# A change to a kernel

A Trainium2 kernel in raw Bass. Each change is traced through the code before it is run; then its result is given, and at the end why.

## The inputs

From the reference program:

~~~python
D_MODEL = 1024
BATCH = 1
SEQ = 512
DEPTH = 1
GRID_W = 64
CTX_LEN = 256
DA_HEADS = 4
DA_HEAD_DIM = 64
DA_V_DIM = 2 * DA_HEAD_DIM
DA_WIDTH = DA_HEADS * DA_V_DIM
HG_HEADS = 4
HG_HEAD_DIM = 128
HG_WIDTH = HG_HEADS * HG_HEAD_DIM
MIX_WIDTH = DA_WIDTH + HG_WIDTH
IN_WIDTH = 3 * DA_WIDTH + 5 * HG_WIDTH
SPLITS = (DA_WIDTH, 2 * DA_WIDTH, 3 * DA_WIDTH, 3 * DA_WIDTH + HG_WIDTH,
          3 * DA_WIDTH + 2 * HG_WIDTH, 3 * DA_WIDTH + 3 * HG_WIDTH, 3 * DA_WIDTH + 4 * HG_WIDTH)
CTX_KV_END = 3 * DA_WIDTH + 3 * HG_WIDTH
CTX_SPLITS = (DA_WIDTH, 2 * DA_WIDTH, 2 * DA_WIDTH + HG_WIDTH, 2 * DA_WIDTH + 2 * HG_WIDTH)
CHUNK = 64
Q_BLOCK = 128
N_EXPERTS = 16
CAPACITY_FACTOR = 2
EXPERT_FF = 1024
ROPE_THETA = 10000.0
NORM_EPS = 1e-6
N_MIXERS = 3
N_LAYERS_A = len(range(0, DEPTH, N_MIXERS))
N_LAYERS_B = len(range(1, DEPTH, N_MIXERS))
N_LAYERS_C = len(range(2, DEPTH, N_MIXERS))
RMS_EPS = 1e-6
D_FF = 4 * D_MODEL
CONV_W = 4
GDN_DK = 128
GDN_DV = 128
def setup_inputs(seed=0):
    out = dict(first_inputs(seed))
    for name, value in second_inputs(seed + 1).items():
        if name != "x":
            out[name + "_2"] = value
    return out
def setup_inputs(seed=0):
    import zlib
    import numpy as np
    out = dict(_drawn_inputs(seed))
    spreads = {}
    factors = {'norm_post_ffn': 3.047,
     'norm_mix_g_2': 3.326,
     'norm_mlp_g_2': 11.962,
     'gdn_o_norm_g_2': 18.12,
     'final_norm_g_2': 7.689}
    for name, (base, spread) in spreads.items():
        noise = np.random.default_rng([zlib.crc32(name.encode()), seed]).standard_normal(out[name].shape)
        drawn = base * np.exp(spread * noise) if base else spread * noise
        out[name] = jnp.asarray(drawn.astype(out[name].dtype))
    for name, factor in factors.items():
        out[name] = (out[name] * factor).astype(out[name].dtype)
    return out
~~~

## The kernel

This version passes the check below. Parts that the changes do not touch are left out, as marked.

~~~python
import math
import numpy as np
import concourse.bass as bass
import concourse.mybir as mybir
F32 = mybir.dt.float32
F32R = mybir.dt.float32r
U8 = mybir.dt.uint8
ALU = mybir.AluOpType
ACT = mybir.ActivationFunctionType
AX = mybir.AxisListType
P = 128
D = 1024
KD = D // P
T = 512
TC = 256
TT = T // P
CT = TC // P
TA = T + TC
AT = TA // P
COLS = 512
# ... lines 21 to 37 left out
S_ADA, S_IN, S_REST, S_OUT, S_EXP, S_GIN, S_GOUT, S_MLP, S_END = 0, 4, 12, 20, 22, 118, 126, 128, 144
RING = 4
IN_ORDER = (2, 0, 1, 3, 4, 5, 6, 7)
def shape_constants():
    i = np.arange(P)
    ident = np.eye(P, dtype=np.float32)
# ... lines 44 to 50 left out
    after = (i[:, None] > i[None, :]).astype(np.float32)
# ... lines 52 to 66 left out
    half = P // 2
    both = (up + low)[:half, :-1, :half]
# ... lines 69 to 76 left out
def allocate(nc):
# ... lines 78 to 81 left out
    m.ring = place("ring", [P, RING, KD, COLS], 0)
    m.table = place("table", [P, TABLE], 64 * KB)
    m.ident = m.table[:, 0:P]
    m.rot = m.table[:, P:2 * P]
    m.upto = m.table[:, 2 * P:3 * P]
    m.after = m.table[:, 3 * P:4 * P]
# ... lines 88 to 115 left out
    def arena(name, shape, kb, dtype=F32):
        size = int(np.prod(shape[1:])) * (1 if dtype == U8 else 4)
        assert kb * KB + size <= 122 * KB + 0, name
        return place(name, shape, work + int(kb * KB), dtype)
    def scratch(name, shape, kb, dtype=F32):
        return place(name, shape, kb * KB, dtype)
    def small(name, shape, at, dtype=F32):
        return place(name, shape, gates + at, dtype)
    m.arena, m.scratch, m.small = arena, scratch, small
    m.bank = nc.alloc_psum_tensor("bank", [P, 8, COLS], F32)
    return m
def slab_source(I, s):
    def cut(w, n, r=0):
        return w[r * D:(r + 1) * D, n * COLS:(n + 1) * COLS].rearrange("(k p) n -> p k n", p=P)
    if s < S_IN:
        return I["w_ada"][0, 2 * P * s:2 * P * (s + 1), 0:2 * D].rearrange("(k p) n -> p k n", p=P)
    if s < S_REST:
        return cut(I["w_in"][0], IN_ORDER[s - S_IN])
    if s < S_OUT:
        return I["w_ada"][0, P * (s - S_REST):P * (s - S_REST + 1), 2 * D:6 * D]
    if s < S_EXP:
        return cut(I["w_out"][0], s - S_OUT)
    if s < S_GIN:
        name, e, r = EXPERT_SLABS[s - S_EXP]
        w = I[{"g": "w_gate", "u": "w_up", "d": "w_down"}[name]]
        return w[0, e, r * COLS:(r + 1) * COLS, :].rearrange("(p k) n -> p k n", p=P)
    if s < S_GOUT:
        return cut(I["gdn_w_in_2"][0], s - S_GIN)
    if s < S_MLP:
        return cut(I["gdn_w_out_2"][0], s - S_GOUT)
    r, n = divmod(s - S_MLP, 4)
# ... lines 147 to 160 stand in the diff
    return max((r for r in range(s) if slot_of(r) == slot_of(s)), default=None)
def stream(eng, m, I, first, last, freed=None):
    for s in range(first, last):
        if freed is not None and slab_before(s) is not None:
            eng.wait_ge(*freed(slab_before(s)))
        eng.dma_start(slab_tile(m, s), slab_source(I, s)).then_inc(m.slab_loaded[slot_of(s)], 16)
def slab_wait(eng, m, s):
    eng.wait_ge(m.slab_loaded[slot_of(s)], 16 * loads_of(s))
def slab_part(m, s, i, by_rows):
    w = m.ring[:, slot_of(s)]
    return w[:, 2 * i:2 * i + 2, :] if by_rows else w[:, :, i * P:(i + 1) * P]
def split_buffers(m, tag, places):
    return [[m.arena(f"{tag}_{n}{b}", [P, KD * P], kb + off, F32R) for n, off in (("hi", 0), ("lo", 4))]
            for b, kb in enumerate(places)]
def shaped(part, by_rows):
    return part[:, :].rearrange("p (k n) -> p k n", n=COLS if by_rows else P)
def product3(pe, out, a, b, start, stop):
    for i, (x, y) in enumerate(((a[0], b[0]), (a[0], b[1]), (a[1], b[0]))):
        mm = pe.matmul(out, x, y, start=(start and i == 0), stop=(stop and i == 2))
# ... lines 180 to 187 left out
def modulation(nc, m, I):
# ... lines 189 to 198 left out
    bank = m.bank
    rows_in = m.sem("rows_in")
    table_in = m.sem("table_in")
    m.first_part = [m.sem(f"in_first_part{i}") for i in range(3)] + [m.slab_loaded[slot_of(S_IN)]]
# ... lines 203 to 217 left out
    with nc.Block() as block:
        @block.sync
        def _(sp):
# ... lines 221 to 233 left out
            for i in range(4):
                sp.dma_start(slab_tile(m, S_IN)[:, 2 * i:2 * i + 2, :], slab_source(I, S_IN)[:, 2 * i:2 * i + 2, :]).then_inc(m.first_part[i], 16)
# ... lines 236 to 242 left out
        def _(pe):
            def turn(k):
                if k >= 2:
                    pe.wait_ge(lat_out, k - 1)
                    pe.wait_ge(ctx_out, k - 1)
                b = 4 + 2 * (k % 2)
                for t in range(AT):
                    if k == 0:
                        pe.wait_ge(xn_ready, t + 1)
                    o = bank[:, b + 1, t * P:(t + 1) * P] if t < CT else bank[:, b, (t - CT) * P:(t - CT + 1) * P]
                    mm = pe.transpose(o, xn[:, t, k * P:(k + 1) * P], m.ident)
                mm.then_inc(turned, 1)
# ... lines 255 to 257 left out
            pe.transpose(bank[:, 0, V_CONV:V_ALL], conv_rows[:, :], m.ident[0:CONV_W * 24, 0:CONV_W * 24]).then_inc(vecs_turned, 1)
            pe.wait_ge(silu_ready, 1)
            for s in range(S_IN):
                slab_wait(pe, m, s)
# ... lines 262 to 275 left out
        def _(act):
# ... lines 277 to 286 left out
            for k in range(KD):
                act.wait_ge(turned, k + 1)
                act.activation(m.hT[:, k, 0:TC], bank[:, 5 + 2 * (k % 2), 0:TC], ACT.Copy).then_inc(ctx_out, 1)
# ... lines 290 to 316 left out
def project_in(nc, m, I):
    bank = m.bank
# ... lines 319 to 321 left out
    NB = len(bufs)
# ... lines 323 to 350 left out
    w_hi, w_lo = m.sem("in_w_hi_ready"), m.sem("in_w_lo_ready")
# ... lines 352 to 388 left out
    with nc.Block() as block:
# ... lines 390 to 396 left out
        def _(pe):
# ... lines 398 to 403 left out
            for q, (s, i, by_rows, made) in enumerate(quarters):
                pe.wait_ge(w_lo, q + 1)
                hi, lo = [shaped(b, by_rows) for b in bufs[q % NB]]
# ... lines 407 to 439 left out
        def _(act):
            def leading(q):
                s, i, by_rows, _ = quarters[q]
                if s > S_IN:
                    slab_wait(act, m, s)
                elif i < 3:
                    act.wait_ge(m.first_part[i], 16)
                else:
                    slab_wait(act, m, s)
# ... lines 449 to 452 left out
                act.activation(shaped(bufs[q % NB][0], by_rows), slab_part(m, s, i, by_rows), ACT.Copy).then_inc(w_hi, 1)
            for k in range(KD):
# ... lines 455 to 459 left out
                act.activation(h[0][:, k, lat], m.hT[:, k, lat], ACT.Copy).then_inc(h_hi, 1)
                act.wait_ge(c_mod, k + 1)
                act.activation(h[0][:, k, ctx], m.hT[:, k, ctx], ACT.Copy).then_inc(c_hi, 1)
            for q in range(NQ):
# ... lines 464 to 471 left out
                for u in quarters[q][3] if completes(q) else []:
# ... lines 473 to 479 left out
                    elif by_act(u):
                        act.wait_ge(product, u + 1)
                        act.activation(dst, bank[:, bank_of[u], 0:n], ACT.Sigmoid if kinds[u] == "forget" else ACT.Copy).then_inc(act_out, 1)
        @block.vector
        def _(dve):
            def rest(q):
                s, i, by_rows, _ = quarters[q]
                dve.wait_ge(w_hi, q + 1)
                hi, lo = [shaped(b, by_rows) for b in bufs[q % NB]]
                dve.tensor_tensor(lo, slab_part(m, s, i, by_rows), hi, ALU.subtract).then_inc(w_lo, 1)
# ... lines 490 to 497 left out
            def sum_lambdas():
# ... lines 499 to 503 left out
                dve.tensor_tensor(diff[:, :], m.vecs[:, V_LB:V_LB + 8], m.vecs[:, V_LB + 8:V_LB + 16], ALU.subtract).then_inc(diff_ready, 1)
            def bounds():
                dve.wait_ge(lam_exp, 1)
                dve.tensor_tensor(m.neg_lam[:, :], le[:, 3:4], le[:, 2:3], ALU.subtract).then_inc(lam_step, 1)
# ... lines 508 to 517 left out
            for k in range(KD):
# ... lines 519 to 521 left out
                dve.tensor_tensor(h[1][:, k, lat], m.hT[:, k, lat], h[0][:, k, lat], ALU.subtract).then_inc(h_lo, 1)
                dve.wait_ge(c_hi, k + 1)
                dve.tensor_tensor(h[1][:, k, ctx], m.hT[:, k, ctx], h[0][:, k, ctx], ALU.subtract).then_inc(c_lo, 1)
# ... lines 525 to 548 left out
def attention(nc, m, I):
    bank, q, k, v, out = m.bank, m.proj["qT"], m.proj["kT"], m.proj["v"], m.mix_da
# ... lines 551 to 575 left out
    with nc.Block() as block:
# ... lines 577 to 580 left out
        def _(pe):
            def turn(w):
                pe.wait_ge(diff_ready, w + 1)
                if w:
                    pe.wait_ge(diffT_ready, 2 * w)
                if w >= 2:
                    pe.wait_ge(pv_out, w - 1)
                for i, (b, first, count) in enumerate(HALVES):
                    for j in range(count):
                        mm = pe.transpose(bank[:, b, j * P:(j + 1) * P], a[:, w % 2, (first + j) * P:(first + j + 1) * P], m.ident)
                    mm.then_inc(turned, 1)
# ... lines 592 to 624 left out
        def _(act):
# ... lines 626 to 631 left out
            for n in range(N + 2):
# ... lines 633 to 635 left out
                if 1 <= n <= N:
                    w = n - 1
                    for i, (b, first, count) in enumerate(HALVES):
                        act.wait_ge(turned, 2 * w + i + 1)
                        act.activation(aT[:, w % 2, first * P:(first + count) * P], bank[:, b, 0:count * P], ACT.Copy).then_inc(diffT_ready, 1)
# ... lines 641 to 643 left out
                if n >= 2:
# ... lines 645 to 647 left out
                    act.activation(out[:, t, h * P:(h + 1) * P], pv, ACT.Copy, scale=ri[:, w, 0:1]).then_inc(pv_out, 1)
# ... lines 649 to 673 left out
def recurrence(nc, m, I):
    bank, q, hv = m.bank, m.proj["hqT"], m.proj["hv"]
    z = (m.proj["zf"], m.proj["zb"])
    kl, qr, S = m.kl, m.qr, m.states
    nL = len(LEVELS)
    H = HEADS
# ... lines 680 to 682 left out
    late = [m.arena(f"hg_late{d}", [P, H * TA // 8], 118 + 1.5 * d) for d in range(2)]
# ... lines 684 to 693 left out
    orders = ([0, 1, 2, 3, 4], [1, 0, 5, 4, 3])
# ... lines 695 to 893 left out
def norm_steps(m, tag, x, xn, st, gate=None, gated=None, weight=None, quarters=False):
    bank = m.bank
    n = Shared()
    n.ready, n.squared, n.rooted, n.inverse, n.gated, n.added = [
        m.sem(f"{tag}_{s}") for s in ("ready", "squared", "rooted", "inverse", "gated", "added")]
# ... lines 899 to 953 left out
    def turn(pe, t):
        pe.wait_ge(n.scaled, t + 1)
        if weight is None:
            pe.wait_ge(n.scaled_act, t + 1)
        for k in range(KD):
            mm = pe.transpose(bank[:, 2 * t + k // 4, (k % 4) * P:(k % 4 + 1) * P], xn[:, t, k * P:(k + 1) * P], m.ident)
            if k % 4 == 3:
                mm.then_inc(n.turned, 1)
    n.act_first, n.act_second, n.dve_gate, n.dve_add, n.dve_second, n.turn = act_first, act_second, dve_gate, dve_add, dve_second, turn
    return n
def split_steps(m, tag, turned, parts):
    bank = m.bank
# ... lines 966 to 981 left out
AHEAD = 4
def ahead_product(pe, m, u, w, h, cols):
    for k in range(KD):
        mm = product3(pe, m.bank[:, u, cols], (w[0][:, k, :], w[1][:, k, :]), (h[0][:, k, cols], h[1][:, k, cols]),
                      k == 0, k == KD - 1)
    return mm
def mix_and_project(nc, m, I):
    bank, hv, hg, da = m.bank, m.proj["hv"], m.proj["hg"], m.mix_da
# ... lines 990 to 1002 left out
    w_hi = m.scratch("out_w_hi", [P, 2, KD, COLS], 32, F32R)
    w_lo = m.scratch("out_w_lo", [P, 2, KD, COLS], 0, F32R)
# ... lines 1005 to 1025 left out
    def turned_half(t, i):
        return bank[:, turn_bank[t] + i, :].rearrange("p (k n) -> p k n", n=P)
    with nc.Block() as block:
# ... lines 1029 to 1051 left out
        def _(pe):
# ... lines 1053 to 1063 left out
            def product_hi(t, half):
                out = bank[:, 2 * t + half, :]
                cols = slice(t * P, (t + 1) * P)
                pe.wait_ge(mix_hi, 2 * t + 2)
                pe.wait_ge(w_hi_out, 2 * half + 2)
                for k in range(KD):
                    pe.matmul(out, m.mixT[:, k, cols], w_hi[:, half, k, :], start=(k == 0), stop=False)
                pe.wait_ge(mix_lo, 2 * t + 2)
                for k in range(KD):
                    pe.matmul(out, a_lo[:, t % 2, k, :], w_hi[:, half, k, :], start=False, stop=False)
            def product_lo(t, half):
                out = bank[:, 2 * t + half, :]
                cols = slice(t * P, (t + 1) * P)
                pe.wait_ge(w_lo_out, 2 * half + 2)
                for k in range(KD):
                    mm = pe.matmul(out, m.mixT[:, k, cols], weight_lo(half)[:, k, :], start=False, stop=(k == KD - 1))
                mm.then_inc(n.ready, 1)
# ... lines 1081 to 1140 left out
        def _(act):
# ... lines 1142 to 1153 left out
            def take(t):
                act.wait_ge(n.turned, 2 * t + 1)
                if t == 0:
                    act.wait_ge(a2_ready, 1)
                for k in range(4):
                    ins = act.activation(m.h2T[:, k, t * P:(t + 1) * P], bank[:, 2 * t, k * P:(k + 1) * P], ACT.Identity,
                                         scale=m.a2[:, k:k + 1], bias=m.mod[:, 16 + k, 0:1])
                ins.then_inc(h_act, 1)
# ... lines 1162 to 1203 left out
        def _(dve):
            def rest(half, g):
                dve.wait_ge(w_hi_out, 2 * half + g + 1)
                dve.scalar_tensor_tensor(out=weight_lo(half)[:, 4 * g:4 * g + 4, :], in0=weight(half, g), scalar=m.mix_w[:, 4 * g:4 * g + 1],
                                         in1=w_hi[:, half, 4 * g:4 * g + 4, :], op0=ALU.mult, op1=ALU.subtract).then_inc(w_lo_out, 1)
# ... lines 1209 to 1213 left out
            def take(t):
                dve.wait_ge(n.turned, 2 * t + 2)
                for k in range(4, KD):
                    ins = dve.tensor_scalar(m.h2T[:, k, t * P:(t + 1) * P], bank[:, 2 * t + 1, (k - 4) * P:(k - 3) * P],
                                            m.a2[:, k:k + 1], m.mod[:, 16 + k, 0:1], ALU.mult, ALU.add)
                ins.then_inc(h_dve, 1)
# ... lines 1220 to 1278 left out
def route(nc, m, I):
    bank = m.bank
    E = EXPERTS
# ... lines 1282 to 1298 left out
    with nc.Block() as block:
# ... lines 1300 to 1320 left out
        def _(dve):
            link = chain(dve, step)
            dve.memset(ones[:, :], 1.0)
            raw = bank[:, 0, 0:TT * E].rearrange("p (t e) -> p t e", e=E)
# ... lines 1325 to 1340 left out
def output_norms(m, done):
    bank, x, xn = m.bank, m.x, m.xn3
# ... lines 1343 to 1355 left out
    w_hi, w_lo = m.sem("gdn_ahead_hi"), m.sem("gdn_ahead_lo")
# ... lines 1357 to 1360 left out
        for half in range(2):
# ... lines 1362 to 1364 left out
    def rest(dve, q):
        hi, lo = [shaped(b, False) for b in m.gdn_ahead[q]]
        dve.wait_ge(w_hi, q + 1)
        dve.tensor_tensor(lo, slab_part(m, S_GIN, q, False), hi, ALU.subtract).then_inc(w_lo, 1)
# ... lines 1369 to 1444 left out
def experts(nc, m, I):
    bank = m.bank
    H = CAP
# ... lines 1448 to 1479 left out
    with nc.Block() as block:
# ... lines 1481 to 1609 left out
        def _(dve):
# ... lines 1611 to 1637 left out
            for e in range(EXPERTS + 1):
# ... lines 1639 to 1655 left out
                if e:
                    i, r = divmod(e - 1, 2)
                    for half in range(2):
                        dst = slice(r * H, (r + 1) * H), slice(half * COLS, (half + 1) * COLS)
                        dve.wait_ge(y_hi, 2 * (e - 1) + half + 1)
                        dve.tensor_tensor(m.y[1][dst], bank[half * H:(half + 1) * H, 7, :], m.y[0][dst], ALU.subtract).then_inc(y_lo, 1)
            tail.vector(dve)
def gdn_project(nc, m, I):
    bank = m.bank
# ... lines 1665 to 1667 left out
    NB = len(bufs)
    late = slice(T // 2, T)
# ... lines 1670 to 1678 left out
    w_hi, w_lo = m.sem("gdn_w_hi_ready"), m.sem("gdn_w_lo_ready")
# ... lines 1680 to 1688 left out
    with nc.Block() as block:
# ... lines 1690 to 1699 left out
        def _(pe):
            def both(k, cols):
                return h[0][:, k, cols], h[1][:, k, cols]
            for q in range(AHEAD):
                ahead_product(pe, m, q, [shaped(b, False) for b in m.gdn_ahead[q]], h, late).then_inc(used, 1)
# ... lines 1705 to 1711 left out
            for q in range(AHEAD, QKV):
                hi, lo = [shaped(b, False) for b in bufs[q % NB]]
                pe.wait_ge(w_lo, q + 1 - AHEAD)
# ... lines 1715 to 1728 left out
            for q in range(QKV, NQ):
                n, i = divmod(q - QKV, 4)
                hi, lo = [shaped(b, True) for b in bufs[q % NB]]
                pe.wait_ge(w_lo, q + 1 - AHEAD)
# ... lines 1733 to 1743 left out
        def _(dve):
            def rest(q):
                by_rows = q >= QKV
                dve.wait_ge(w_hi, q + 1 - AHEAD)
                hi, lo = [shaped(b, by_rows) for b in bufs[q % NB]]
                dve.tensor_tensor(lo, slab_part(m, S_GIN + q // 4, q % 4, by_rows), hi, ALU.subtract).then_inc(w_lo, 1)
            dve.tensor_reduce(fold[:, :], m.ident.rearrange("p (g n) -> p n g", g=4)[:, 0:2 * GH, :], AX.X, ALU.add).then_inc(fold_ready, 1)
# ... lines 1751 to 1785 left out
        def _(act):
            def leading(q):
                slab_wait(act, m, S_GIN + q // 4)
                if q >= AHEAD + NB:
                    act.wait_ge(used, q - NB + 1)
                act.activation(shaped(bufs[q % NB][0], q >= QKV), slab_part(m, S_GIN + q // 4, q % 4, q >= QKV),
                               ACT.Copy).then_inc(w_hi, 1)
# ... lines 1793 to 1795 left out
            for u in range(QKV):
                if u + NB >= AHEAD + NB:
                    leading(u + NB)
                if u == AHEAD - 1:
                    act.wait_ge(parts_ready, 1)
                    act.activation(partial[:, :], bank[:, 7, :], ACT.Copy).then_inc(parts_out, 1)
                if u == AHEAD:
                    act.wait_ge(folded, 1)
                    act.activation(m.rates[:, :, :], bank[:, 6, 0:TT * 2 * GH].rearrange("p (t n) -> p t n", t=TT), ACT.Copy).then_inc(rates_out, 1)
# ... lines 1805 to 1819 left out
            for n in range(2):
                for t in range(TT):
# ... lines 1822 to 1825 left out
                    act.activation(m.gate[:, t, n * COLS:(n + 1) * COLS], bank[:, 4 * n + t, :], ACT.Copy).then_inc(gate_out, 1)
# ... lines 1827 to 1832 left out
def gdn_pairs(nc, m, I):
    bank = m.bank
# ... lines 1835 to 1872 left out
    done = m.sem("pair_done")
# ... lines 1874 to 1883 left out
    with nc.Block() as block:
# ... lines 1885 to 1908 left out
        def _(pe):
            def turn(n):
                kind, h = flat[n]
                if n >= 2:
                    prior = flat[n - 2][0]
                    if prior in (K, Q):
                        pe.wait_ge(squared, count((K, Q), n - 1))
                    if prior == K:
                        pe.wait_ge(k_out, count((K,), n - 1))
                    if prior == V:
                        pe.wait_ge(v_out, count((V,), n - 1))
                    if prior == G:
                        pe.wait_ge(g_exp, 1)
                if kind == G:
                    for t in range(TT):
                        for i, tri in enumerate((m.upto, m.after, m.ones[:, :])):
                            at = (3 * t + i) * GH
                            mm = pe.matmul(bank[:, 6 + n % 2, at:at + GH], tri, m.g[:, t, :], start=True, stop=True)
                    mm.then_inc(g_sums, 1)
                    return
                for t in range(TT):
                    mm = pe.transpose(unit_bank(n)[:, t, :], m.qkvT[:, first_row[kind] + h, t * P:(t + 1) * P], m.ident)
                mm.then_inc(turned, 1)
# ... lines 1932 to 1957 left out
        def _(act):
            def take(n):
                kind, h = flat[n]
                if kind == V:
                    return
                if kind == G:
                    act.wait_ge(g_sums, 1)
                    act.activation(m.decays[:, :, :, :], bank[:, 6 + n % 2, 0:3 * TT * GH].rearrange("p (t s n) -> p s t n", t=TT, s=3),
                                   ACT.Exp).then_inc(g_exp, 1)
                    return
                act.wait_ge(turned, count((K, Q, V), n + 1))
                u = count((K, Q), n)
                if u >= 2:
                    act.wait_ge(summed, u - 1)
                act.activation(sq[:, u % 2, :], bank[:, 6 + n % 2, :], ACT.Square).then_inc(squared, 1)
                if kind == K:
                    act.activation(tokens(m.ktok, h), unit_bank(n), ACT.Copy).then_inc(k_out, 1)
            for n in range(place(1)):
                take(n)
            for p in range(NP):
                o = 2 * (p % 2)
                act.wait_ge(d_ready, p + 1)
                if p >= 2:
                    act.wait_ge(done, p - 1)
# ... lines 1982 to 1987 left out
                act.activation(eT[:, p % 2, :], bank[:, o + 1, :], ACT.Copy).then_inc(eT_ready, 1)
# ... lines 1989 to 1994 left out
        def _(dve):
            link = chain(dve, step)
            def take(n):
                kind, h = flat[n]
                if kind == G:
                    return
                if kind == V:
                    dve.wait_ge(turned, count((K, Q, V), n + 1))
                    dve.tensor_tensor(tokens(m.vtok, h), unit_bank(n),
                                      beta_len[:, :, h:h + 1].to_broadcast([P, TT, P]), ALU.mult).then_inc(v_out, 1)
                    return
                u = count((K, Q), n)
                dve.wait_ge(squared, u + 1)
                dve.tensor_reduce(ss[:, 0 if kind == K else 1, :, h:h + 1], sq[:, u % 2, :].rearrange("p (t x) -> p t x", t=TT),
                                  AX.X, ALU.add).then_inc(summed, 1)
# ... lines 2010 to 2022 left out
            for p in range(NP):
# ... lines 2024 to 2039 left out
                dve.tensor_tensor(neg, neg, ee[:, p % 2, :], ALU.mult).then_inc(done, 1)
# ... lines 2041 to 2050 left out
def gdn_inverse(nc, m, I):
    bank = m.bank
# ... lines 2053 to 2059 left out
    ident, upper = m.inv_ident, m.inv_upper
# ... lines 2061 to 2066 left out
    NB = 2 * TT
# ... lines 2068 to 2080 left out
    with nc.Block() as block:
# ... lines 2082 to 2085 left out
        def _(pool):
# ... lines 2087 to 2094 left out
            for t in range(TT):
                pool.wait_ge(sig, t + 1)
                pool.tensor_tensor(m.gate[:, t, :], m.gate[:, t, :], sg[:, :], ALU.mult).then_inc(gated, 1)
# ... lines 2098 to 2101 left out
        def _(pe):
# ... lines 2103 to 2133 left out
            def turn(r):
                l, c = rounds[r]
                pe.wait_ge(merged, r + 1)
                if r >= 2:
                    pe.wait_ge(lower_out, r - 1)
                for g in range(G):
                    mm = pe.transpose(bank[:, 6 + r % 2, g * P:(g + 1) * P], upper[:, c, g].rearrange("p s n -> p (s n)"), m.ident)
                mm.then_inc(lower_ready, 1)
# ... lines 2142 to 2155 left out
        def _(act):
            def take_lower(r):
# ... lines 2158 to 2161 left out
                act.activation(lower[:, c].rearrange("p g d n -> p (g d n)"), bank[:, 6 + r % 2, :], ACT.Copy).then_inc(lower_out, 1)
            def take_x(r):
# ... lines 2164 to 2167 left out
                if l < last:
                    act.activation(X[:, r % 2].rearrange("p d g n -> p d (g n)"), bank[:, 2 * (r % 2):2 * (r % 2) + 2, 0:G * B], ACT.Copy).then_inc(x_out, 1)
                else:
                    act.activation(X[:, r % 2, 1], x_bank(r, 1), ACT.Copy).then_inc(x_out, 1)
# ... lines 2172 to 2174 left out
            for r in range(TT, N + 1):
# ... lines 2176 to 2182 left out
                if at == 1 and t < TT:
                    if t:
                        act.wait_ge(gated, t)
                    act.activation(sg[:, :], m.gate[:, t, :], ACT.Sigmoid).then_inc(sig, 1)
            act.wait_ge(zero_set, 1)
            act.wait_ge(merged, N - TT)
            for d in range(2):
                act.activation(invT[half(d), :, :, half(d)].rearrange("p c h n -> p (c h) n"),
                               upper[half(d)].rearrange("p c g s n -> p (c g s) n"), ACT.Copy)
        @block.vector
        def _(dve):
            dve.wait_ge(masks_set, 2)
            for r, (l, c) in enumerate(rounds):
# ... lines 2196 to 2198 left out
                        dve.wait_ge(lower_ready, r - TT + 1)
                    dve.copy_predicated(upper[:, c].rearrange("p g s n -> p s g n"),
                                        masks[:, l].unsqueeze(1).unsqueeze(1).to_broadcast([P, 2, G, B]),
                                        bank[:, delta_base(r):delta_base(r) + 2, 0:G * B].rearrange("p s (g n) -> p s g n", g=G)).then_inc(merged, 1)
# ... lines 2203 to 2215 stand in the diff
    unused = m.arena("gate_root_of_eps", [P, 1], 121.25)
    def cut(h):
        return slice(h * P, (h + 1) * P)
    with nc.Block() as block:
        @block.tensor
        def _(pe):
            for c in range(TT):
                tok = slice(c * P, (c + 1) * P)
# ... lines 2224 to 2234 left out
                for g in range(2):
# ... lines 2236 to 2238 left out
                    for h in range(4):
                        mm = pe.matmul(bank[:, 4 + g, cut(h)], m.invT[:, n, h, :], m.vtok[:, c, cut(4 * g + h)], start=True, stop=True)
                    mm.then_inc(new_ready, 1)
                for g in range(2):
                    n = 2 * c + g
                    pe.wait_ge(late_ready, n + 1)
                    for h in range(4):
                        mm = pe.matmul(bank[:, g, cut(h)], m.ktok[:, c, cut(4 * g + h)], late[:, g, cut(h)], start=True, stop=True)
# ... lines 2247 to 2251 left out
                        pe.wait_ge(o_out, n - 1)
                    for h in range(4):
                        mm = pe.matmul(bank[:, 6 + g, cut(h)], m.qkT[:, n, h, :], new[:, g, cut(h)], start=True, stop=True)
                    mm.then_inc(o_ready, 1)
# ... lines 2256 to 2261 stand in the diff
                    gate.act_square(act, c - 1)
                for g in range(2):
                    n = 2 * c + g
                    act.wait_ge(late_ready, n + 1)
                    if c:
                        act.wait_ge(o_ready, n - 1)
                    act.activation(new[:, g, :], bank[:, 4 + g, :], ACT.Copy).then_inc(new_out, 1)
                if c:
                    gate.act_root(act, c - 1)
                for g in range(2 if c else 0):
                    act.wait_ge(qs_ready, 2 * (c - 1) + g + 1)
                    if c >= 2:
                        act.wait_ge(o_out, 2 * (c - 1) + g + 1)
                    for h in range(4):
                        ins = act.activation(oi[:, g, cut(h)], bank[:, 2 + g, cut(h)], ACT.Copy,
                                             scale=m.decays[:, 0, c, 4 * g + h:4 * g + h + 1])
# ... lines 2278 to 2283 stand in the diff
                for g in range(2 if c else 0):
                    dve.wait_ge(ks_ready, 2 * (c - 1) + g + 1)
                    for h in range(4):
                        v = m.vtok[:, c, cut(4 * g + h)]
# ... lines 2288 to 2291 left out
                if c:
                    gate.dve_sum(dve, c - 1)
                for g in range(2):
                    n = 2 * c + g
                    dve.wait_ge(new_ready, n + 1)
                    dve.tensor_tensor(late[:, g, :].rearrange("p (h n) -> p h n", h=4),
# ... lines 2298 to 2318 left out
                for g in range(2):
# ... lines 2320 to 2322 left out
                    if c:
                        dve.wait_ge(oi_ready, n - 1)
                        dve.tensor_tensor(o, bank[:, 6 + g, :], oi[:, g, :], ALU.add).then_inc(o_out, 1)
                    else:
                        dve.tensor_copy(o, bank[:, 6 + g, :]).then_inc(o_out, 1)
def gate_steps(m):
    o, gate = m.vtok, m.gate
# ... lines 2330 to 2334 left out
    n.squared, n.added, n.summed, n.rooted, n.inverse, n.scaled, n.done = [
        m.sem(f"gdn_gate_{s}") for s in ("squared", "added", "summed", "rooted", "inverse", "scaled", "done")]
# ... lines 2337 to 2342 left out
    def dve_sum(dve, t):
        dve.wait_ge(n.squared, t + 1)
        dve.tensor_reduce(ss[:, t, :], heads(sq[:, :]), AX.X, ALU.add).then_inc(n.added, 1)
        dve.wait_ge(n.added, t + 1)
        dve.tensor_tensor(ss[:, t, :], ss[:, t, :], m.q_eps[:, t, :], ALU.add).then_inc(n.summed, 1)
# ... lines 2348 to 2353 left out
    def act_scale(act, t):
        act.wait_ge(n.inverse, t + 1)
        for h in range(GH):
            cut = slice(h * P, (h + 1) * P)
            ins = act.activation(o[:, t, cut], o[:, t, cut], ACT.Copy, scale=rstd[:, t, h:h + 1])
        ins.then_inc(n.scaled, 1)
    def dve_gate(dve, t):
        dve.wait_ge(n.scaled, t + 1)
        dve.tensor_tensor(o[:, t, :], o[:, t, :], gate[:, t, :], ALU.mult).then_inc(n.done, 1)
    n.act_square, n.dve_sum, n.act_root, n.dve_inverse, n.act_scale, n.dve_gate = (
        act_square, dve_sum, act_root, dve_inverse, act_scale, dve_gate)
    return n
def gdn_project_out(nc, m, I):
    bank = m.bank
    x_in = m.sem("x3_again")
# ... lines 2369 to 2389 stand in the diff
            def start(u):
                pe.wait_ge(w_lo, u + 1)
                pe.wait_ge(h.lo_out, TT)
                ahead_product(pe, m, u, [shaped(b, False) for b in m.mlp_bufs[u]], m.h4_parts, early)
# ... lines 2394 to 2417 stand in the diff
            start(2)
            start(3)
# ... lines 2420 to 2467 stand in the diff
def mlp(nc, m, I, out):
    bank, x = m.bank, m.x
    GROUPS = D_FF // D
    h_parts = m.h4_parts
    up = (m.arena("up_hi", [P, KD, T], 64, F32R), m.arena("up_lo", [P, KD, T], 80, F32R))
    bufs = m.mlp_bufs
    NB = len(bufs)
# ... lines 2475 to 2479 left out
    quarters = [(S_MLP + 4 * g + j, i, g, j - 2 if j >= 2 else None) for g in range(GROUPS) for j in range(4) for i in range(4)]
    NQ = len(quarters)
    w_hi, w_lo = m.sem("mlp_w_hi_ready"), m.sem("mlp_w_lo_ready")
# ... lines 2483 to 2487 left out
    done, stored = m.sem("final_done"), m.sem("y_stored")
    y = out[0].rearrange("(t p) d -> p t d", p=P)
    def ups(q):
        return sum(n is None for _, _, _, n in quarters[:q])
    with nc.Block() as block:
        @block.sync
        def _(sp):
# ... lines 2495 to 2497 left out
            for t in range(TT):
                sp.wait_ge(done, t + 1)
# ... lines 2500 to 2502 left out
        def _(pe):
            for u in range(AHEAD):
                ahead_product(pe, m, u, [shaped(b, False) for b in bufs[u]], h_parts, slice(T // 2, T)).then_inc(used, 1)
            for q, (s, i, g, n) in list(enumerate(quarters))[AHEAD:]:
                pe.wait_ge(w_lo, q + 1 - AHEAD)
                hi, lo = [shaped(b, n is not None) for b in bufs[q % NB]]
# ... lines 2509 to 2526 left out
        def _(act):
            def leading(q):
                s, i, _, n = quarters[q]
                slab_wait(act, m, s)
                act.wait_ge(used, q - NB + 1)
                act.activation(shaped(bufs[q % NB][0], n is not None), slab_part(m, s, i, n is not None), ACT.Copy).then_inc(w_hi, 1)
            for q, (s, i, g, n) in enumerate(quarters):
# ... lines 2534 to 2541 left out
                if n is None:
                    act.wait_ge(squared, u + 1)
                    act.activation(up[0][:, u % KD, :], sq[:, u % 2, :], ACT.Copy).then_inc(up_hi, 1)
# ... lines 2545 to 2561 left out
        def _(dve):
            def rest(q):
                s, i, _, n = quarters[q]
                dve.wait_ge(w_hi, q + 1 - AHEAD)
                hi, lo = [shaped(b, n is not None) for b in bufs[q % NB]]
                dve.tensor_tensor(lo, slab_part(m, s, i, n is not None), hi, ALU.subtract).then_inc(w_lo, 1)
            for q, (s, i, g, n) in enumerate(quarters):
                if n is None:
                    u = ups(q)
                    dve.wait_ge(up_hi, u + 1)
                    dve.tensor_tensor(up[1][:, u % KD, :], sq[:, u % 2, :], up[0][:, u % KD, :], ALU.subtract).then_inc(up_lo, 1)
# ... lines 2573 to 2577 left out
                if q + NB < NQ:
                    rest(q + NB)
            dve.wait_ge(w_in, 16)
            for t in range(TT):
# ... lines 2582 to 2584 left out
                dve.scalar_tensor_tensor(out=x[:, t, :], in0=x[:, t, :], scalar=st[:, 2, t:t + 1], in1=w[:, :],
                                         op0=ALU.mult, op1=ALU.mult).then_inc(done, 1)
# ... lines 2587 to 2591 left out
def ada_slab(m, s):
    return m.ring[:, slot_of(s)].rearrange("p a b -> p (a b)").rearrange("p (k n) -> p k n", k=2)
# ... lines 2594 to 2596 left out
        mm = pe.matmul(m.bank[q:q + 32, b + g // 4, :], m.silu_c[:, k, :], w[:, g * COLS:(g + 1) * COLS],
                       start=(k == first), stop=(k == last), skip_group_check=True)
    return mm
def slab_tile(m, s):
    if s < S_IN:
        return ada_slab(m, s)
    if S_EXP <= s < S_GIN:
        return expert_slab(m, s)
    w = m.ring[:, slot_of(s)]
# ... lines 2606 to 2612 stand in the diff
    m.hT = m.arena("hT", [P, KD, TA], 60)
    m.proj = {
        "qT": m.arena("qT", [P, HEADS, T], 0), "kT": m.arena("kT", [P, HEADS, TA], 8),
        "v": m.arena("v", [P, AT, COLS], 20), "zf": m.arena("zf", [P, HEADS, TA], 32),
# ... lines 2617 to 2624 left out
    m.kl = (m.scratch("hk0", [P, HEADS, TA], 32), m.scratch("hk1", [P, HEADS, TA], 44))
# ... lines 2626 to 2638 left out
    NB = 2 * TT
    m.x_spill = nc.dram_tensor("x3_spill", (P, TT, D), F32).ap()
    m.qkvT = m.arena("qkvT", [P, 3 * GH, T], 48)
    m.gate = m.arena("gdn_gate", [P, TT, D], 96)
    m.vtok = m.arena("gdn_vtok", [P, TT, D], 0)
# ... lines 2644 to 2646 left out
    m.negA = m.scratch("gdn_negA", [P, NB, 4, P], 0)
    m.inv = m.scratch("gdn_inv", [P, NB, 4, P], 16)
    m.rates = m.small("rates", [P, TT, 2 * GH], 0)
    m.beta = m.small("beta", [P, TT, GH], 256)
    m.neg_beta = m.small("neg_beta", [P, TT, GH], 384)
    m.neg_beta_decay = m.small("neg_beta_decay", [P, TT, GH], 512)
# ... lines 2653 to 2659 stand in the diff
        held.append(nc.alloc_semaphore(name))
        return held[-1]
    m.sem = sem
    for stage in STAGES:
# ... lines 2664 to 2688 left out
    I = {name: nc.dram_tensor(name, a.shape, mybir.dt.from_np(a.dtype), kind="ExternalInput").ap()
         for name, a in arrays.items()}
# ... lines 2691 to 2694 left out
~~~

## The check

Each version is built for the chip and then run in the instruction-level simulator with its race detector on. The run must end, and the outputs must be finite and agree with the reference within bounds. A version can fail by a data race, a semaphore race, a deadlock, NaN or inf, wrong values, a read of memory that it has not written, or a refusal by the build. The simulator fills memory that was never written with NaN and refuses most reads of bytes that still belong to an earlier tile.

## Change 1, to the kernel above

~~~diff
--- before.py
+++ after.py
@@ -147,14 +147,14 @@
     return cut(I["mlp_w1_2"][0], 2 * r + n) if n < 2 else cut(I["mlp_w2_2"][0], n - 2, r)
 EXPERT_SLOTS = (3, 0, 1, 7, 4, 5, 6, 2)
 SLOTS = len(EXPERT_SLOTS)
-ONCE = 8
+ONCE, MLP_FIRST = 8, 9
 def slot_of(s):
     if S_IN <= s < S_OUT:
         return s % 2
     if S_EXP <= s < S_GIN:
         n = s - S_EXP
         return ONCE if n == SLOTS else EXPERT_SLOTS[(n - (n > SLOTS)) % SLOTS]
-    return s % RING
+    return MLP_FIRST if s == S_MLP else s % RING
 def loads_of(s):
     return sum(slot_of(r) == slot_of(s) for r in range(s + 1))
 def slab_before(s):
@@ -2203,13 +2203,20 @@
                 else:
                     dve.tensor_copy(invT[half(0), c, :, half(1)].rearrange("p (g s) n -> p s g n", s=2),
                                     bank[half(0), 4:6, 0:G * B].rearrange("p s (g n) -> p s g n", g=G)).then_inc(merged, 1)
+def gdn_out_piece(q):
+    return slice(2 * (q % 4), 2 * (q % 4) + 2)
+def gdn_out_leading(m, act, q):
+    w = m.ring[:, (S_GOUT + q // 4) % RING, gdn_out_piece(q), :]
+    act.activation(m.gout_hi[:, q // 4, gdn_out_piece(q), :], w, ACT.Copy).then_inc(m.gout_split, 1)
 def gdn_scan(nc, m, I):
     bank = m.bank
     NB = TT * 2
     S = m.arena("gdn_state", [P, 2, COLS], 112)
     new = m.arena("gdn_new", [P, 2, COLS], 116)
-    oi = m.scratch("gdn_o_state", [P, 2, COLS], 0)
-    late = m.scratch("gdn_new_decayed", [P, 2, COLS], 4)
+    oi = m.scratch("gdn_o_state", [P, 2, COLS], 24)
+    late = m.scratch("gdn_new_decayed", [P, 2, COLS], 28)
+    m.gout_hi = m.scratch("gdn_out_w_hi", [P, 2, KD, COLS], 0, F32R)
+    m.gout_split = m.sem("gdn_out_w_hi_ready")
     ks_ready, r_ready, new_ready, new_out, late_ready, qs_ready, o_ready, ds_ready, oi_ready, o_out, s_ready = [
         m.sem(f"scan_{n}") for n in ("ks", "r", "new", "new_out", "late", "qs", "o", "ds", "oi", "o_out", "s")]
     gate = m.gate_steps = gate_steps(m)
@@ -2256,6 +2263,10 @@
         @block.scalar
         def _(act):
             act.activation(unused[:, :], m.eps[:, :], ACT.Sqrt)
+            slab_wait(act, m, S_GOUT)
+            slab_wait(act, m, S_GOUT + 1)
+            gdn_out_leading(m, act, 0)
+            gdn_out_leading(m, act, 1)
             for c in range(TT):
                 if c:
                     act.wait_ge(o_out, 2 * c)
@@ -2278,6 +2289,10 @@
                     ins.then_inc(oi_ready, 1)
                 if 1 <= c < TT - 1:
                     gate.act_scale(act, c - 1)
+                    gdn_out_leading(m, act, c + 3)
+                if c == 0:
+                    gdn_out_leading(m, act, 2)
+                    gdn_out_leading(m, act, 3)
         @block.vector
         def _(dve):
             for c in range(TT):
@@ -2369,21 +2384,34 @@
     weight = m.arena("mlp_norm_rows", [P, D], 112)
     st = m.arena("out3_stats", [P, 8, TT], 121.5)
     m.h4_parts = (m.arena("h4T_hi", [P, KD, T], 16, F32R), m.arena("h4T_lo", [P, KD, T], 48, F32R))
-    m.mlp_bufs = split_buffers(m, "mlp_w", (0, 8, 96, 104))
+    places = (0, 8, 96, 104)
+    m.mlp_bufs = split_buffers(m, "mlp_w", places)
+    raw = [m.arena(f"mlp_raw{b}", [P, KD, P], kb + 4) for b, kb in enumerate(places)]
+    raw_in = [m.sem(f"mlp_raw_in{b}") for b in range(AHEAD)]
     n = norm_steps(m, "out3", m.x, m.xn4, st, weight=weight)
     h = split_steps(m, "h4", n.turned, m.h4_parts)
     weight_in = m.sem("mlp_norm_in")
     w_hi, w_lo = m.sem("mlp_ahead_hi"), m.sem("mlp_ahead_lo")
     early = slice(0, T // 2)
     gate = m.gate_steps
-    o_turned, o_act, o_dve = m.sem("og_turned"), m.sem("og_by_act"), m.sem("og_by_dve")
+    og_hi = m.arena("ogT_hi", [P, 2, KD, P], 64, F32R)
+    og_lo = m.arena("ogT_lo", [P, 2, KD, P], 72, F32R)
+    gout_hi, gout_lo = m.gout_hi, m.scratch("gdn_out_w_lo", [P, 2, KD, COLS], 32, F32R)
+    gout_rest = m.sem("gdn_out_w_lo_ready")
+    o_turned, o_hi, o_lo = m.sem("og_turned"), m.sem("og_hi_ready"), m.sem("og_lo_ready")
+    def turned_half(t, i):
+        return bank[:, (2 * t if t else 6) + i, :].rearrange("p (k n) -> p k n", n=P)
     with nc.Block() as block:
         @block.sync
         def _(sp):
             sp.dma_start(m.x[:, :, :], m.x_spill).then_inc(x_in, 16)
             sp.dma_start(weight[:, :], I["norm_mlp_g_2"][0:1, :].partition_broadcast(P)).then_inc(weight_in, 16)
-            stream(sp, m, I, S_MLP, S_MLP + 2)
-            stream(sp, m, I, S_MLP + 2, S_MLP + RING, lambda s: (n.ready, 2 * TT))
+            sp.wait_ge(gate.done, TT)
+            sp.wait_ge(o_turned, 2 * TT)
+            for b in range(AHEAD):
+                sp.dma_start(raw[b][:, :, :], slab_source(I, S_MLP)[:, :, b * P:(b + 1) * P]).then_inc(raw_in[b], 16)
+            sp.wait_ge(n.ready, 2 * TT)
+            stream(sp, m, I, S_MLP + 1, S_MLP + RING)
             sp.wait_ge(weight_in, 16)
         @block.tensor
         def _(pe):
@@ -2394,24 +2422,40 @@
             def turn_gated(t):
                 pe.wait_ge(gate.done, t + 1)
                 for k in range(KD):
-                    mm = pe.transpose(bank[:, 2 * t + k // 4, (k % 4) * P:(k % 4 + 1) * P], m.vtok[:, t, k * P:(k + 1) * P], m.ident)
+                    mm = pe.transpose(turned_half(t, k // 4)[:, k % 4, :], m.vtok[:, t, k * P:(k + 1) * P], m.ident)
                     if k % 4 == 3:
                         mm.then_inc(o_turned, 1)
+            def product_hi(t, half):
+                out = bank[:, 2 * t + half, :]
+                pe.wait_ge(o_hi, 2 * t + 2)
+                if t:
+                    pe.wait_ge(o_lo, 2 * t + 2)
+                pe.wait_ge(m.gout_split, 4 * half + 4)
+                for k in range(KD):
+                    pe.matmul(out, og_hi[:, t % 2, k, :], gout_hi[:, half, k, :], start=(k == 0), stop=False)
+                if t == 0:
+                    pe.wait_ge(o_lo, 2)
+                for k in range(KD):
+                    pe.matmul(out, og_lo[:, t % 2, k, :], gout_hi[:, half, k, :], start=False, stop=False)
+            def product_lo(t, half):
+                pe.wait_ge(gout_rest, 4 * half + 4)
+                for k in range(KD):
+                    mm = pe.matmul(bank[:, 2 * t + half, :], og_hi[:, t % 2, k, :], gout_lo[:, half, k, :], start=False, stop=(k == KD - 1))
+                mm.then_inc(n.ready, 1)
             turn_gated(0)
             turn_gated(1)
-            for t in range(TT):
-                pe.wait_ge(o_act, t + 1)
-                pe.wait_ge(o_dve, t + 1)
-                for half in range(2):
-                    slab_wait(pe, m, S_GOUT + half)
-                    for k in range(KD):
-                        mm = pe.matmul(bank[:, 2 * t + half, :], m.ogT[:, k, t * P:(t + 1) * P], m.ring[:, (S_GOUT + half) % RING, k, :],
-                                       start=(k == 0), stop=(k == KD - 1))
-                    mm.then_inc(n.ready, 1)
-                    if t and half == 0:
-                        n.turn(pe, t - 1)
-                    if t < TT - 2 and half == 0:
-                        turn_gated(t + 2)
+            product_hi(0, 0)
+            product_hi(0, 1)
+            product_lo(0, 0)
+            product_lo(0, 1)
+            for t in range(1, TT):
+                product_hi(t, 0)
+                product_lo(t, 0)
+                if t + 1 < TT:
+                    turn_gated(t + 1)
+                n.turn(pe, t - 1)
+                product_hi(t, 1)
+                product_lo(t, 1)
             start(0)
             start(1)
             n.turn(pe, TT - 1)
@@ -2420,48 +2464,64 @@
         @block.scalar
         def _(act):
             def take(t):
-                act.wait_ge(o_turned, 2 * t + 1)
-                act.activation(m.ogT[:, 0:4, t * P:(t + 1) * P], bank[:, 2 * t, :].rearrange("p (k n) -> p k n", n=P), ACT.Copy).then_inc(o_act, 1)
+                for i in range(2):
+                    act.wait_ge(o_turned, 2 * t + i + 1)
+                    if t >= 2:
+                        act.wait_ge(n.ready, 2 * (t - 1))
+                    act.activation(og_hi[:, t % 2, 4 * i:4 * i + 4, :], turned_half(t, i), ACT.Copy).then_inc(o_hi, 1)
             take(0)
+            gdn_out_leading(m, act, 6)
+            gdn_out_leading(m, act, 7)
             gate.act_square(act, TT - 1)
             take(1)
             gate.act_scale(act, TT - 2)
             gate.act_root(act, TT - 1)
             gate.act_scale(act, TT - 1)
-            take(2)
             for t in range(TT):
+                if t and t + 1 < TT:
+                    take(t + 1)
                 if t:
                     h.act_hi(act, t - 1)
-                if t == 1:
-                    take(3)
-                    slab_wait(act, m, S_MLP)
+                if t == 2:
                     for q in range(AHEAD):
-                        act.activation(shaped(m.mlp_bufs[q][0], False), slab_part(m, S_MLP, q, False), ACT.Copy).then_inc(w_hi, 1)
+                        act.wait_ge(raw_in[q], 16)
+                        act.activation(shaped(m.mlp_bufs[q][0], False), raw[q][:, :, :], ACT.Copy).then_inc(w_hi, 1)
                 n.act_second(act, t)
             h.act_hi(act, TT - 1)
         @block.vector
         def _(dve):
+            def rest(q):
+                w = m.ring[:, (S_GOUT + q // 4) % RING, gdn_out_piece(q), :]
+                dve.wait_ge(m.gout_split, q + 1)
+                dve.tensor_tensor(gout_lo[:, q // 4, gdn_out_piece(q), :], w, gout_hi[:, q // 4, gdn_out_piece(q), :],
+                                  ALU.subtract).then_inc(gout_rest, 1)
             def take(t):
-                dve.wait_ge(o_turned, 2 * t + 2)
-                dve.tensor_copy(m.ogT[:, 4:8, t * P:(t + 1) * P], bank[:, 2 * t + 1, :].rearrange("p (k n) -> p k n", n=P)).then_inc(o_dve, 1)
+                for i in range(2):
+                    dve.wait_ge(o_hi, 2 * t + i + 1)
+                    dve.tensor_tensor(og_lo[:, t % 2, 4 * i:4 * i + 4, :], turned_half(t, i), og_hi[:, t % 2, 4 * i:4 * i + 4, :],
+                                      ALU.subtract).then_inc(o_lo, 1)
             take(0)
+            for q in range(4):
+                rest(q)
+            gate.dve_sum(dve, TT - 1)
+            for q in range(4, 8):
+                rest(q)
             take(1)
-            gate.dve_sum(dve, TT - 1)
             gate.dve_gate(dve, TT - 2)
             gate.dve_inverse(dve, TT - 1)
             gate.dve_gate(dve, TT - 1)
-            take(2)
             dve.wait_ge(x_in, 16)
             dve.wait_ge(weight_in, 16)
             for t in range(TT):
+                if t and t + 1 < TT:
+                    take(t + 1)
                 if t:
                     h.dve_lo(dve, t - 1)
-                if t == 1:
-                    take(3)
+                if t == 2:
                     for q in range(AHEAD):
                         hi, lo = [shaped(b, False) for b in m.mlp_bufs[q]]
                         dve.wait_ge(w_hi, q + 1)
-                        dve.tensor_tensor(lo, slab_part(m, S_MLP, q, False), hi, ALU.subtract).then_inc(w_lo, 1)
+                        dve.tensor_tensor(lo, raw[q][:, :, :], hi, ALU.subtract).then_inc(w_lo, 1)
                 n.dve_add(dve, t)
                 n.dve_second(dve, t)
             h.dve_lo(dve, TT - 1)
@@ -2606,7 +2666,7 @@
     return w.rearrange("p a b -> p (a b)") if S_REST <= s < S_OUT else w
 def build(nc, I, out, stop=None, dump=None):
     m = allocate(nc)
-    m.slab_loaded = [nc.alloc_semaphore(f"slab_loaded{i}") for i in range(SLOTS + 1)]
+    m.slab_loaded = [nc.alloc_semaphore(f"slab_loaded{i}") for i in range(SLOTS + 2)]
     m.slabs = [m.ring[:, i] for i in range(RING)] + [
         m.arena(f"expert_slab{i}", [P, KD, COLS], kb)[:, :, :] for i, kb in enumerate((0, 16, 106, 32, 64))]
     m.xn1 = m.arena("xn1", [P, AT, D], 24)
@@ -2653,7 +2713,6 @@
     m.g = m.small("g_log", [P, TT, GH], 640)
     m.decays = m.small("decays", [P, 3, TT, GH], 768)
     m.q_eps = m.small("q_eps", [P, TT, GH], 1152)
-    m.ogT = m.arena("ogT", [P, KD, T], 64)
     m.xn4 = m.arena("xn4", [P, TT, D], 80)
     held = []
     def sem(name):
~~~

### Trace

1. The diff, in order.
 - `slot_of(S_MLP)` becomes 9.
 - `gdn_out_piece` and `gdn_out_leading` read ring slots 2 and 3, write `m.gout_hi` and increment `gout_split`.
 - In the scan, `oi` moves to 24 KiB and `late` to 28; `gout_hi` takes scratch 0 to 32. The scalar queue gains six of the eight pieces: q=0,1 up front, 2,3 at c=0, and c+3 at c=1,2.
 - In project_out: `raw` and `raw_in`; `og_hi`/`og_lo` at arena 64 and 72; `gout_lo` at scratch 32; `turned_half`.
 - SP loads raw pieces, then slabs 129 to 131.
 - PE uses `product_hi` and `product_lo`; the scalar and vector queues are reordered.
 - One more slab semaphore; `m.ogT` goes.

2. Slots and counts. S_GOUT is 126, so slabs 126 and 127 sit in ring slots 2 and 3. S_MLP is 128. Slabs 129, 130, 131 use slots 1, 2, 3, and slab 132 uses slot 0. `slab_loaded` has SLOTS+2 = 10 entries, so index 9 exists. Does anything index `m.ring[:, 9]`? `slab_tile` is called only by `stream`, which now starts at S_MLP+1. The printed MLP `leading` waits on `used` at q-NB+1, so it starts at q=4, which is slab 129. `loads_of(132)` no longer counts 128, and 128 no longer increments slot 0. These agree.

3. One consequence: `slab_before(132)` was 128 and is now 124. The MLP stream's `freed` argument is in left-out lines. If it is a linear count, it becomes smaller, perhaps negative. As memory this is harmless: slot 0 holds `gout_hi` half 0, last read before the MLP block. How a negative bound would be accepted is not visible.

4. Scratch bytes in the scan. Each ring slot is 8*512*4 = 16 KiB. `gout_hi` is 32 KiB, and each piece is 2*512*4 = 4 KiB, so piece q is at 4q to 4q+4 KiB. The scan writes q = 0,1,2,3, then c+3 = 4 and 5: bytes 0 to 24 KiB. Does that meet `oi` (24 to 28) or `late` (28 to 32)? No; pieces 6 and 7, which would, are written in project_out's scalar queue, after the scan block. `negA` and `inv` at 0 to 32 are earlier named scratch; the scan's printed reads use `invT`, `qkT`, `ktok` and `qkvT`. The places of `invT` and of the gate's `sq` are left out, so an overlap with 0 to 24 KiB can neither be shown nor excluded.

5. Source of the pieces. `slab_wait(act, m, S_GOUT)` and the next wait stand before piece 0, so both slabs have landed. Total pieces: 2+2+2 in the scan and 2 in project_out = 8; `product_hi` waits `4 * half + 4`, i.e. 4 and 8. Reachable. `gout_split` is made in the scan and used in the next stage, as `gate.done` is.

6. `gout_lo` at scratch 32 to 64 KiB is exactly slots 2 and 3. Does `rest(q)` destroy weights that the scalar queue still needs? `rest(q)` waits `gout_split >= q+1`, and its output is the same piece it reads, element for element. It is an in-place subtraction of two SBUF inputs, which the Vector page keeps out of the two-port modes, so there is no half-split reordering. PE reads after `gout_rest` 4 or 8. Closed.

7. PSUM banks. `turned_half` gives t=0: banks 6,7; t=1: 2,3; t=2: 4,5; t=3: 6,7. Products go to 2t and 2t+1.
 - `product_hi(0,*)` writes 0 and 1, while the turned copies are in 6,7 and 2,3.
 - `product_hi(1,0)` writes bank 2 after `o_hi` 4 and `o_lo` 4, so both readers of banks 2 and 3 are done.
 - `turn_gated(3)` reuses 6,7; PE already waited `o_hi` 2 and `o_lo` 2 for t=0.
 - For t=3, products wait for counts 8 and 8.
 - `n.turn(t-1)` writes 2t-2 and 2t-1 after the `scaled` wait, past the norm's read of the product.
 The readers of one half are ordered by `o_hi`, so the scalar and vector engines do not share a bank at that point.

8. Buffer pair `og_hi[:, t % 2]`. `take(2)` waits `n.ready >= 2`, the two `product_lo(0, *)` increments; `take(3)` waits 4, those of t=1. The Trainium skill's tensor engine page says matmuls complete in program order, so those counts cover every read. The vector write of `og_lo` follows `o_hi`, hence the same wait. Ordered.

9. Deadlock walk.
 - PE: turns 0,1, products 0, product(1,0), turn 2, n.turn(0), product(1,1), product(2,0), turn 3, n.turn(1), and so on.
 - Scalar: take(0), pieces 6,7, square(3), take(1), scale, root, scale, act_second(0), take(2). take(2) needs `o_turned` 6 from turn 2, after product(1,0), which needs take(1) on both queues and `gout_rest` 4. All earlier.
 - Vector: take(0), rest 0 to 3, sum(3), rest 4 to 7, take(1), gate(2). Sum(3) needs square(3), which precedes scalar take(1). Turn 2 needs `gate.done` 3, issued before the main loop.
 - n.turn(0) needs the t=0 norm, whose `n.ready` 2 comes from products 0.
 - At t=2 the scalar queue waits `raw_in`; SP waits `gate.done` 4 and `o_turned` 8, from turn 3, which needs `gate(3)` and product(2,0), hence take(2). No later scalar instruction is required. No cycle.
 - At t=3 no `take` runs, and n.turn(2) needs norm 2, whose `n.ready` 6 comes from product(2,1).

10. Raw pieces. `raw[b]` is at 4, 12, 100 and 108 KiB, each 8*128*4 = 4 KiB, equal to `mlp_w_lo`. Old owners are `vtok` (0 to 16) and `gate` (96 to 112). `gate.done` 4 closes the gating reads, and `o_turned` 8 the PE reads of `vtok`. The hi halves at 0, 8, 96 and 104 are written after `raw_in`, so after both. `lo` is subtracted in place, after `w_hi`. Each piece has its own semaphore with one 16. Closed.

11. Slab reloads. SP waits `n.ready` 8 before 129 to 131 enter slots 1, 2, 3. That count is the last `product_lo`, so every PE read of `gout_hi` and `gout_lo` is over, and vector reads precede through `gout_rest`. The missing `freed` argument is covered.

12. Values. The product is hi·hi + lo·hi + hi·lo; start falls at k=0 of the first loop, stop at the last of the third. The k index of `og_hi` is 4i+k, matching `turned_half(t, k // 4)`. `start(0..3)` waits `w_lo` u+1 and the vector queue issues four.

13. Weighing. No printed line yields a fault. The riskiest new access is `gout_hi` over 0 to 32 KiB next to `oi` and `late`, closed by pieces 6 and 7 being deferred to project_out. Residual doubt is in the unseen addresses of the gate's square buffer and `invT`, and in the wait for slab 132. The forecast is a pass.

Verdict before the run: it passes the check (chance of passing: 72 in 100).

### Result

The version passed the check.

## Why change 1 passed

A near version failed with a data race:

~~~text
PsumBankConflict: PSUM bank conflict (core 0): PE WRITE(bank) and the earlier DVE READ(bank) both use PSUM bank 0, partitions 0-31, and nothing orders them: the earlier instruction is DVE instruction #935 and engine PE is only synchronized with DVE instructions through #934.
Prior Instruction I-11908 : DVE TensorTensor wait:S[og_hi_ready]>=1 out=[dt.float32r@ogT_lo_11399_set:[[2048, 128], [1, 512]]] in=[dt.float32@bank_set:[[4096, 128], [1, 512]], dt.float32r@ogT_hi_11398_set:[[2048, 128], [1, 512]]] op=AluOpType.subtract  update:S[og_lo_ready]++1
[cut]
~~~

From that version to this one:

~~~diff
--- before.py
+++ after.py
@@ -2401,5 +2401,5 @@
     o_turned, o_hi, o_lo = m.sem("og_turned"), m.sem("og_hi_ready"), m.sem("og_lo_ready")
     def turned_half(t, i):
-        return bank[:, 2 * t + i, :].rearrange("p (k n) -> p k n", n=P)
+        return bank[:, (2 * t if t else 6) + i, :].rearrange("p (k n) -> p k n", n=P)
     with nc.Block() as block:
         @block.sync
@@ -2429,8 +2429,11 @@
                 out = bank[:, 2 * t + half, :]
                 pe.wait_ge(o_hi, 2 * t + 2)
+                if t:
+                    pe.wait_ge(o_lo, 2 * t + 2)
                 pe.wait_ge(m.gout_split, 4 * half + 4)
                 for k in range(KD):
                     pe.matmul(out, og_hi[:, t % 2, k, :], gout_hi[:, half, k, :], start=(k == 0), stop=False)
-                pe.wait_ge(o_lo, 2 * t + 2)
+                if t == 0:
+                    pe.wait_ge(o_lo, 2)
                 for k in range(KD):
                     pe.matmul(out, og_lo[:, t % 2, k, :], gout_hi[:, half, k, :], start=False, stop=False)
~~~

The easiest place to break is the PSUM bank that holds the turned gated rows while the first product starts. In `product_hi`, the first eight matmuls write `bank[:, 2 * t + half, :]` and, for t = 0, run after the waits for `o_hi` and `m.gout_split`, with no wait for `o_lo`. The vector engine may then still be reading the turned half for `og_lo`.

The near version put t = 0's turned rows in banks 0 and 1, the product's own banks, and waited for `o_lo` only after the first matmul loop. The message shows exactly that: a PE write and the DVE subtract that makes `og_lo` on bank 0, with nothing ordering them.

This version closes it in two ways. `(2 * t if t else 6) + i` moves t = 0's rows to banks 6 and 7, so `product_hi(0, 0)` and `product_hi(0, 1)` write banks 0 and 1, which no `og_lo` subtract reads. For t from 1 on, turned rows and product share banks 2t and 2t+1, and `pe.wait_ge(o_lo, 2 * t + 2)` now stands before the first matmul. Bank 6 is taken again by `turn_gated(3)`, after PE has waited for `o_lo` 2 and more.

The deciding rule, that accesses to one bank and 32-partition quadrant by two engines must be ordered, comes from the message and from the Trainium skill's PSUM page, which makes such a collision a hardware error.

The trace in hindsight. The forecast was right. Step 7 decided it: it placed t = 0's turned rows in banks 6 and 7, and found `o_hi` 4 and `o_lo` 4 before bank 2 is written. That is what separates this version from the near one, though step 13 ranked the `gout_hi` scratch range as the riskier access.

Two details are false, and neither bears on the verdict. Step 2 says that `slab_tile` is called only by `stream`, but the modulation stage also calls it, as `slab_tile(m, S_IN)`; that call uses ring slot 0, so slot 9 is still never indexed there. Step 4 lists `qkvT` among the scan's printed reads, but no printed line of the scan reads it; the printed operands include `vtok` instead.

Steps 3 and 4 rested on left-out lines: the later `freed` argument, and the addresses of `invT` and the gate's square buffer. The pass settles these doubts for the simulator: no race or stale read was reported there. It settles nothing about the chip.

To carry over. When a product is started after only the high part of its operand is ready, check that the bank it writes is not the one from which another engine still reads the turned data for the low part, for the first tile as well as the later ones.
